# A change to a kernel

A Trainium2 kernel in raw Bass. Each change is traced through the code before it is run; then its result is given, and at the end why.

## The inputs

From the reference program:

~~~python
D_MODEL = 2048
BATCH = 1
SEQ = 256
DEPTH = 2
HEAD_DIM = 64
BLOCK = 128
GROUP_WIDTH = D_MODEL // 4
MIX_WIDTH = 4 * GROUP_WIDTH
ROPE_THETA = 10000.0
NEG_INF = -1e30
LN_EPS = 1e-5
RMS_EPS = 1e-5
A_HEADS = GROUP_WIDTH // HEAD_DIM
A_KV_HEADS = 2
SWA_WINDOW = 128
B_HEADS = GROUP_WIDTH // (2 * HEAD_DIM)
B_VDIM = 2 * HEAD_DIM
C_HEADS = GROUP_WIDTH // HEAD_DIM
DILATION_PAIRS = ((128, 1), (512, 4), (2048, 16))
D_HEADS = GROUP_WIDTH // HEAD_DIM
IDX_HEADS = 8
IDX_DIM = 64
DSA_TOPK_MAX = 256
PEER_HEADS = 8
PEER_TOPK = 16
N_KEYS = 128
N_EXPERTS = N_KEYS * N_KEYS
PEER_QDIM = 256
PEER_HALF = PEER_QDIM // 2
PEER_BLOCK = 128
ALPHA = (2 * DEPTH) ** 0.25
BETA = (8 * DEPTH) ** -0.25
VALUE_SLOTS = (2, 5, 8, 11)
IN_WIDTH = sum(IN_SPLITS)
kernel_name = 'hybrid_headgroup_swa_diff_dilated_dsa_peer_deepnorm'
_drawn_inputs = setup_inputs
def setup_inputs(seed: int = 0) -> dict:
    key = jax.random.key(seed)
    ks = jax.random.split(key, 14)
    f = jnp.float32
    offsets = np.concatenate([[0], np.cumsum(IN_SPLITS)])
    col_scale = np.ones((IN_WIDTH,), np.float32)
    for slot in VALUE_SLOTS:
        col_scale[offsets[slot]:offsets[slot + 1]] = BETA
    x = jax.random.normal(ks[0], (BATCH, SEQ, D_MODEL), f)
    w_in = jax.random.normal(ks[1], (DEPTH, D_MODEL, IN_WIDTH), f) * (D_MODEL ** -0.5) * jnp.asarray(col_scale)
    attn_sinks = 0.5 * jax.random.normal(ks[2], (DEPTH, A_HEADS), f)
    diff_lambda = 0.1 * jax.random.normal(ks[3], (DEPTH, 4, HEAD_DIM), f)
    diff_norm_g = 1.0 + 0.02 * jax.random.normal(ks[4], (DEPTH, B_VDIM), f)
    w_out = jax.random.normal(ks[5], (DEPTH, MIX_WIDTH, D_MODEL), f) * (MIX_WIDTH ** -0.5) * BETA
    ln1_g = 1.0 + 0.02 * jax.random.normal(ks[6], (DEPTH, D_MODEL), f)
    ln1_b = 0.02 * jax.random.normal(ks[7], (DEPTH, D_MODEL), f)
    peer_wq = jax.random.normal(ks[8], (DEPTH, D_MODEL, PEER_HEADS * PEER_QDIM), f) * (D_MODEL ** -0.5)
    peer_keys = jax.random.normal(ks[9], (DEPTH, PEER_HEADS, 2, N_KEYS, PEER_HALF), f) * (PEER_HALF ** -0.5)
    peer_u = jax.random.normal(ks[10], (DEPTH, N_EXPERTS, D_MODEL), f) * (D_MODEL ** -0.5)
    peer_v = jax.random.normal(ks[11], (DEPTH, N_EXPERTS, D_MODEL), f) * BETA * (PEER_HEADS ** -0.5)
    ln2_g = 1.0 + 0.02 * jax.random.normal(ks[12], (DEPTH, D_MODEL), f)
    ln2_b = 0.02 * jax.random.normal(ks[13], (DEPTH, D_MODEL), f)
    return {'x': x, 'w_in': w_in, 'attn_sinks': attn_sinks, 'diff_lambda': diff_lambda,
            'diff_norm_g': diff_norm_g, 'w_out': w_out, 'ln1_g': ln1_g, 'ln1_b': ln1_b,
            'peer_wq': peer_wq, 'peer_keys': peer_keys, 'peer_u': peer_u, 'peer_v': peer_v,
            'ln2_g': ln2_g, 'ln2_b': ln2_b}
def setup_inputs(seed=0):
    import zlib
    import numpy as np
    out = dict(_drawn_inputs(seed))
    spreads = {}
    factors = {'attn_sinks': 8.0, 'diff_lambda': 5.29, 'diff_norm_g': 7.636}
    for name, (base, spread) in spreads.items():
        noise = np.random.default_rng([zlib.crc32(name.encode()), seed]).standard_normal(out[name].shape)
        drawn = base * np.exp(spread * noise) if base else spread * noise
        out[name] = __import__('jax').numpy.asarray(drawn.astype(out[name].dtype))
    for name, factor in factors.items():
        out[name] = (out[name] * factor).astype(out[name].dtype)
    return out
~~~

## The kernel

This version passes the check below. Parts that the changes do not touch are left out, as marked.

~~~python
from contextlib import ExitStack
import math
import numpy as np
import concourse.bass as bass
from concourse import mybir
F32 = mybir.dt.float32
F32R = mybir.dt.float32r
U32 = mybir.dt.uint32
ALU = mybir.AluOpType
ACT = mybir.ActivationFunctionType
AX = mybir.AxisListType.X
P = 128
DEPTH, D, L = 2, 2048, 256
NB = L // P
DC = D // P
W = 512
HD = 64
# ... lines 18 to 20 left out
NRAW, NSPLIT = 4, 4
BODY = 2 * NRAW
# ... lines 23 to 26 left out
SCALE = HD ** -0.5
# ... lines 28 to 30 left out
NE = NKEY * NKEY
G_AQ, G_BQ, G_BK, G_CQ, G_CK, G_DQ, G_IQ, G_MIX, G_BV, G_CV = range(10)
NG_IN = 10
KC = HT // W
HPG = DC // KC
NT = NE // P
N_IN, N_OUT, N_WQ, N_U, N_V = NG_IN * HPG, D // W * HPG, D // W * HPG, 2 * NT, 2 * NT
AT_IN = 0
AT_OUT = AT_IN + N_IN
AT_WQ = AT_OUT + N_OUT
AT_U = AT_WQ + N_WQ
AT_V = AT_U + N_U
N_HALVES = AT_V + N_V
# ... lines 44 to 62 left out
def score_operands(kind, h, part):
# ... lines 64 to 66 left out
        return PAIR["bq"] + h, PAIR["bk"] + h, part
    if kind == "C":
# ... lines 69 to 75 stand in the diff
    g_dram = nc.dram_tensor("gelu_scratch", [NKEY, P, L], F32, kind="Internal").ap()
    with ExitStack() as ctx:
        def sb(name, shape, dt=F32):
            return ctx.enter_context(nc.sbuf_tensor(name, shape, dt))
        x = sb("x", [P, NB, D])
        xh = sb("xh", [P, DC, L], F32R)
        xl = sb("xl", [P, DC, L], F32R)
# ... lines 83 to 86 left out
        scr = sb("scr", [P, 4096])
        ident = sb("ident", [P, P])
        iota_k = sb("iota_k", [P, NKEY])
        par = sb("par", [P, 8 + 128 + 4])
        st = sb("st", [P, 4, N_ITEMS])
        small = sb("small", [P, 80])
# ... lines 93 to 98 stand in the diff
        key_now = sb("key_now", [P, 2, NKEY])
        cand = sb("cand", [P, PK * PK])
# ... lines 101 to 109 left out
        lay_b = par[:, 136:140]
# ... lines 111 to 118 left out
        qk_t, at = region(0, 32, L)
        vals, at = region(at, NB, V_END)
        mixed, at = region(at, NB, D)
        bias_causal, at = region(at, L)
        bias_swa, at = region(at, L)
        bias_dil, at = region(at, L)
        count_dil, at = region(at, L)
        trig, at = region(at, NB, 2, HD)
        lamp_b, at = region(at, 4 * HD)
        assert at <= 16384
        ln_gb, at = region(0, 2, D)
        q_t, at = region(at, 2 * PH, L)
        keys_sb, at = region(at, 2 * PH, NKEY)
        assert at <= 16384
        gates = arena[:, :].rearrange("p (i t) -> p i t", t=P)
# ... lines 134 to 139 stand in the diff
        relu = [scr[:, 2048 + i * L:2048 + (i + 1) * L] for i in range(2)]
        iscore = [scr[:, 2560 + b * L:2560 + (b + 1) * L] for b in range(NB)]
# ... lines 142 to 157 left out
        bank = [ctx.enter_context(nc.psum_tensor(f"bank{i}", [P, W], F32)) for i in range(8)]
        first_sem = ctx.enter_context(nc.semaphore("setup_loaded"))
        first_in = [ctx.enter_context(nc.semaphore(f"first_in{i}")) for i in range(NRAW)]
        sems = []
        def sem(name):
            s = ctx.enter_context(nc.semaphore(name))
            sems.append(s)
            return s
        raw_in = [sem(f"raw_in{i}") for i in range(NRAW)]
        hi_done, lo_done, half_used = sem("hi_done"), sem("lo_done"), sem("half_used")
        par_in, mask_in = sem("par_in"), sem("mask_in")
        turned, turn_hi, turn_lo = sem("turned"), sem("turn_hi"), sem("turn_lo")
# ... lines 170 to 173 left out
        exp_done, sink_exp = sem("exp_done"), sem("sink_exp")
        mixed_probs, p_turned, p_stored = sem("mixed_probs"), sem("p_turned"), sem("p_stored")
        pv_done, head_out = sem("pv_done"), sem("head_out")
        rms_sum, rms_root, rms_scaled, mixed_done = sem("rms_sum"), sem("rms_root"), sem("rms_scaled"), sem("mixed_done")
# ... lines 178 to 185 stand in the diff
        gate_arg, gate_exp, routed = sem("gate_arg"), sem("gate_exp"), sem("routed")
        route_step = sem("route_step")
        sel_turned, sel_stored = sem("sel_turned"), sem("sel_stored")
# ... lines 189 to 194 left out
        prod_done, ah_done, al_done = sem("prod_done"), sem("ah_done"), sem("al_done")
        y_done = sem("y_done")
        dve_step = sem("dve_step")
        with nc.Block() as block:
            @block.sync
            def _(sp):
                sp.dma_start(x[:], x_in).then_inc(first_sem, 16)
                sp.dma_start(ident[:], eye).then_inc(first_sem, 16)
                sp.dma_start(iota_k[:], iota.partition_broadcast(P)).then_inc(first_sem, 16)
# ... lines 204 to 209 stand in the diff
                if len(t.shape) == 2:
                    return s
                names = [f"d{i}" for i in range(len(t.shape) - 1)]
                return s.rearrange(f"a {' '.join(names)} -> (a {names[0]}) {' '.join(names[1:])}")
            with nc.Block() as block:
                @block.sync
                def _(sp):
# ... lines 217 to 219 left out
                    def tiles(t):
                        def src(m):
# ... lines 222 to 227 left out
                    sp.dma_start(sinks_b, sinks[bass.ds(layer, 1)].partition_broadcast(P)).then_inc(par_in, 16)
                    sp.dma_start(lamp_b, lamp[bass.ds(layer, 1)].partition_broadcast(P)).then_inc(par_in, 16)
# ... lines 230 to 235 stand in the diff
                    sp.dma_start(count_dil, masks[3]).then_inc(mask_in, 16)
                    stream(w_in, AT_IN, N_IN, 1)
# ... lines 238 to 274 left out
                            load(tiles(v_t), AT_V, i, j)
                    with sp.Fori(1, 12) as i:
# ... lines 277 to 282 stand in the diff
                        sp.wait_ge(lo_done, N_HALVES - BODY + 2 * j + 2)
                        sp.dma_start(raw[j][:], w_in[bass.ds((layer + 1) % DEPTH, 1), j].rearrange("a p n -> (a p) n")
# ... lines 285 to 319 stand in the diff
                            pe.wait_ge(qk_stored, g * NB + (b + 1 - NB))
                        for j in range(4):
                            last = pe.transpose(bank[4 + b][:, j * P:(j + 1) * P], rt[b][:, j * P:(j + 1) * P], ident[:])
# ... lines 323 to 339 stand in the diff
                        in_group(i * 2 + 1, 1, i * 2)
                    in_group(6, 0, 5)
# ... lines 342 to 344 left out
                    def indexer_scores(k):
                        b, h = k // 8, k % 8
                        K = (b + 1) * P
# ... lines 348 to 353 left out
                    def scores(u):
                        kind, h, b, items = UNITS[u]
                        K = (b + 1) * P
# ... lines 357 to 398 left out
                    for u in range(n_units + 1):
# ... lines 400 to 403 left out
                        if u >= 1:
                            values(u - 1)
# ... lines 406 to 424 stand in the diff
                                for c4 in range(KC):
                                    c = kc * KC + c4
# ... lines 427 to 482 left out
                                    gate_step(i * 4 + (b * STEPS + j // 2), j // 2 % 2)
                    for j in range(BODY):
# ... lines 485 to 493 stand in the diff
                            pe.matmul(y, a_h, vl, start=False, stop=False)
                            last = pe.matmul(y, a_l, vh, start=False, stop=stop)
                        return last
# ... lines 497 to 509 left out
                            gather(i, j)
# ... lines 511 to 522 stand in the diff
                        if at == AT_IN and isinstance(i, int) and i == 0:
                            act.wait_ge(first_in[j // 2], layer * 16 + 16)
                        else:
                            act.wait_ge(raw_in[j // 2], i * 16 + at // BODY * 16)
                        if not first:
# ... lines 528 to 538 stand in the diff
                                       bank[4 + b][:].rearrange("p (a b) -> p a b", a=4), ACT.Copy).then_inc(qk_stored, 1)
                    def store_v(g, at):
                        act.wait_ge(half_used, AT_IN + HPG * (g + 1))
                        for b in range(NB):
                            act.activation(vals[:, b, at:at + W], bank[2 * (g % 2) + b][:], ACT.Copy).then_inc(v_stored, 1)
                    def store_q_group(g):
# ... lines 545 to 553 stand in the diff
                                split_hi(AT_IN, g, kc)
                            if (g, kc) == (2, 0):
# ... lines 556 to 562 left out
                    def indexer_relu(k):
                        K = (k // 8 + 1) * P
# ... lines 565 to 568 left out
                    def exps(u):
                        kind, h, b, items = UNITS[u]
                        K = (b + 1) * P
                        for n in items:
# ... lines 573 to 577 left out
                            if kind == "A":
                                act.activation(small[:, 16 + n:17 + n], sinks_b[:, h:h + 1], ACT.Exp,
                                               bias=st[:, 1, n:n + 1]).then_inc(sink_exp, 1)
# ... lines 581 to 583 left out
                    for u in range(n_units):
                        if u + 1 < n_units:
                            exps(u + 1)
                        K = (UNITS[u][2] + 1) * P
# ... lines 588 to 593 left out
                        if u == AT_ROOT:
                            act.wait_ge(rms_sum, 8)
                            act.activation(small[:, 48:56], small[:, 40:48], ACT.Sqrt, bias=lay_b[:, 2:3],
# ... lines 597 to 617 stand in the diff
                            store_q_group(m // BODY - 1)
                    for j in range(NSPLIT - 1):
# ... lines 620 to 682 left out
                    def second_body(i, j, last=False):
                        if j % 2 == 0 and not (last and j + 2 >= BODY):
                            act.wait_ge(half_used, i * BODY + (AT_V + j))
                            a_high(i + (j // 2 + 1) // NRAW, (j // 2 + 1) % NRAW)
# ... lines 687 to 700 stand in the diff
                            if g:
# ... lines 702 to 710 left out
                    def first_keys(s, p, first=False):
                        if not first:
                            pool.wait_ge(gate_mm, s - 1)
                        pool.tensor_copy(key_cols[p], sel_t[:, 0, bass.ds(s * TG, TG)]).then_inc(cols_done, 1)
                        pool.wait_ge(cols_done, 1)
                        for t in range(TG):
# ... lines 717 to 731 stand in the diff
                            pool.tensor_copy(key_now[:], key_s[b][:, bass.ds(h * 2, 2), :]).then_inc(key_copied, 1)
# ... lines 733 to 741 left out
                        first_keys(b * STEPS + 1, 1, first=(b == 0))
# ... lines 743 to 749 stand in the diff
                    def mark(ins):
                        step[0] += 1
                        ins.then_inc(dve_step, 1)
                        return step[0]
                    def own(n):
                        dve.wait_ge(dve_step, n)
                    def split_lo(at, i, j):
# ... lines 757 to 769 stand in the diff
                            dve.wait_ge(roped, g * NB + (b + 1 - NB))
                        src = bank[2 * parity(g) + b][:, 0:heads * HD].rearrange("p (h e) -> p h e", e=HD)
# ... lines 772 to 777 left out
                        return dve.tensor_tensor(r[:, :, HALF:HD], src[:, :, 0:HALF], sin[:, :, HALF:HD], ALU.mult
# ... lines 779 to 787 stand in the diff
                    dve.tensor_tensor_reduce(out=lamp_b[:, 2 * HD:3 * HD], in0=lamp_b[:, 2 * HD:3 * HD], in1=lamp_b[:, 3 * HD:4 * HD],
                                             scale=1.0, scalar=0.0, op0=ALU.mult, op1=ALU.add,
                                             accum_out=small[:, 1:2]).then_inc(lam_sum, 2)
# ... lines 791 to 822 left out
                    def indexer_add(k):
                        b, h = k // 8, k % 8
                        K = (b + 1) * P
# ... lines 826 to 854 left out
                    def row_max(u):
                        kind, h, b, items = UNITS[u]
                        K = (b + 1) * P
# ... lines 858 to 885 left out
                    def finish_probs(u, n):
                        kind, h, b, items = UNITS[u]
                        K = (b + 1) * P
# ... lines 889 to 932 left out
                    for u in range(n_units + 2):
# ... lines 934 to 954 left out
                        if u - 2 in SPLIT_UNITS:
                            split_lo(AT_OUT, 0, SPLIT_UNITS.index(u - 2))
# ... lines 957 to 1000 stand in the diff
                    for m in range(NSPLIT, N_OUT):
# ... lines 1002 to 1013 stand in the diff
                    def route_body(i, b, h):
                        done = [0]
# ... lines 1016 to 1128 left out
                    def second_body(i, last=False):
                        for j in range(BODY):
# ... lines 1131 to 1135 left out
                            ahead = j + NSPLIT
                            if not last or ahead < BODY:
                                split_lo(AT_V, i + ahead // BODY, ahead % BODY)
# ... lines 1139 to 1160 stand in the diff
def _masks():
    q, k = np.arange(P)[:, None] + P, np.arange(2 * P)[None, :]
# ... lines 1163 to 1178 left out
def kernel(x, w_in, attn_sinks, diff_lambda, diff_norm_g, w_out, ln1_g, ln1_b, peer_wq, peer_keys, peer_u, peer_v,
# ... lines 1180 to 1183 left out
        np.asarray(a) for a in (x, w_in, w_out, peer_wq, peer_keys, peer_u, peer_v))
# ... lines 1185 to 1189 left out
    arrays = {
# ... lines 1191 to 1193 left out
        "wq": _row_tiles(peer_wq),
        "keys": peer_keys.reshape(DEPTH, 2 * PH, NKEY, P).transpose(0, 3, 1, 2),
# ... lines 1196 to 1201 stand in the diff
        "layer_consts": np.array([[v, 1.0 - v, EPS, 0.0] for v in lam_init], np.float32),
        "rope": _rope(),
# ... lines 1204 to 1215 left out
~~~

## The check

Each version is built for the chip and then run in the instruction-level simulator with its race detector on. The run must end, and the outputs must be finite and agree with the reference within bounds. A version can fail by a data race, a semaphore race, a deadlock, NaN or inf, wrong values, a read of memory that it has not written, or a refusal by the build. The simulator fills memory that was never written with NaN and refuses most reads of bytes that still belong to an earlier tile.

## Change 1, to the kernel above

~~~diff
--- before.py
+++ after.py
@@ -69,7 +69,7 @@
         return PAIR["cq"] + h // 2, PAIR["ck"] + h // 2, h % 2
     return PAIR["dq"] + h // 2, PAIR["dk"], h % 2
 def build(nc, x_in, w_in, w_out, wq, keys, u_t, v_t, ln, sinks, lamp, subg, layer_consts,
-          rope, masks, eye, iota, out):
+          rope, masks, eye, iota, ln_cols, out):
     UNITS, N_ITEMS = units()
     n_units = len(UNITS)
     a_dram = nc.dram_tensor("gates_scratch", [NKEY, P, P], F32, kind="Internal").ap()
@@ -93,6 +93,7 @@
         key_cols = [small[:, 64 + i * 4:68 + i * 4] for i in range(2)]
         stats = sb("stats", [P, NB, 4, 6])
         norm = sb("norm", [P, NB, 5])
+        cols_1, cols_2 = sb("cols_1", [P, 2, DC]), sb("cols_2", [P, 2, DC])
         sel = sb("sel", [P, 3, NB, NSEL])
         sel_t = sb("sel_t", [P, 3, L])
         gelu_out = [sb(f"gelu_out{i}", [P, L]) for i in range(2)]
@@ -134,6 +135,7 @@
         ra = [scr[:, b * W:(b + 1) * W] for b in range(NB)]
         rb = [scr[:, 1024 + b * W:1024 + (b + 1) * W] for b in range(NB)]
         rt = [scr[:, 2048 + b * W:2048 + (b + 1) * W] for b in range(NB)]
+        turn_f = [scr[:, i * 2 * L:(i + 1) * 2 * L] for i in range(2)]
         masked = [scr[:, i * L:(i + 1) * L] for i in range(2)]
         probs = [scr[:, 512 + i * L:512 + (i + 1) * L] for i in range(4)]
         probs_t = [scr[:, 1536 + i * L:1536 + (i + 1) * L] for i in range(2)]
@@ -178,8 +180,9 @@
         lam_sum, lam_exp = sem("lam_sum"), sem("lam_exp")
         out_evac = sem("out_evac")
         ln_in, ln_var, ln_root, ln_factors = sem("ln_in"), sem("ln_var"), sem("ln_root"), sem("ln_factors")
-        ln_normed, ln_scaled = sem("ln_normed"), sem("ln_scaled")
-        ln_done, ln_done_pool, ln_done_last = sem("ln_done"), sem("ln_done_pool"), sem("ln_done_last")
+        normed_act, normed_dve = sem("normed_act"), sem("normed_dve")
+        turn_full, b0_done, ln_scaled, residual_ready = sem("turn_full"), sem("b0_done"), sem("ln_scaled"), sem("residual_ready")
+        cols_in = sem("cols_in")
         keys_in, q_group, q_stored = sem("keys_in"), sem("q_group"), sem("q_stored")
         keyed, keys_stored = sem("keyed"), sem("keys_stored")
         key_copied, key_read = sem("key_copied"), sem("key_read")
@@ -204,6 +207,12 @@
                 for j in range(NRAW):
                     sp.dma_start(raw[j][:], w_in[0, j]).then_inc(first_in[j], 16)
                 sp.wait_ge(first_sem, 48)
+            @block.gpsimd
+            def _(pool):
+                pool.memset(ln_gb[:, 0, :], 1.0)
+                pool.memset(ln_gb[:, 1, :], 0.0)
+                pool.memset(cols_2[:, 0, :], 1.0)
+                pool.memset(cols_2[:, 1, :], 0.0)
         with nc.Fori(0, DEPTH) as layer:
             def of_layer(t):
                 s = t[bass.ds(layer, 1)]
@@ -230,6 +239,7 @@
                     sp.dma_start(subg_b, subg[bass.ds(layer, 1)].partition_broadcast(P)).then_inc(par_in, 16)
                     sp.dma_start(lay_b, layer_consts[bass.ds(layer, 1)].partition_broadcast(P)).then_inc(par_in, 16)
                     sp.dma_start(trig.rearrange("p a b c -> p (a b c)"), rope).then_inc(par_in, 16)
+                    sp.dma_start(cols_1[:], ln_cols[bass.ds(layer, 1), 0].rearrange("a p c n -> (a p) c n")).then_inc(cols_in, 16)
                     sp.dma_start(bias_causal, masks[0]).then_inc(mask_in, 16)
                     sp.dma_start(bias_swa, masks[1]).then_inc(mask_in, 16)
                     sp.dma_start(bias_dil, masks[2]).then_inc(mask_in, 16)
@@ -277,6 +287,7 @@
                         second(i)
                     sp.dma_start(ln_gb, ln[bass.ds(layer, 1), 1:2].rearrange("a b c n -> (a b) (c n)").partition_broadcast(P)
                                  ).then_inc(ln_in, 16)
+                    sp.dma_start(cols_2[:], ln_cols[bass.ds(layer, 1), 1].rearrange("a p c n -> (a p) c n")).then_inc(cols_in, 16)
                     with sp.Fori(12, NT // NRAW) as i:
                         second(i)
                     for j in range(NRAW):
@@ -285,35 +296,37 @@
                                      ).then_inc(first_in[j], 16)
                 @block.tensor
                 def _(pe):
-                    def turn(r, src):
-                        for k in range(DC // 2):
-                            n = r * (DC // 2) + k
-                            if n >= 4:
-                                pe.wait_ge(turn_lo, n - 3)
-                            if r == 2 and k % 2 == 0:
-                                q = k // 2
-                                pe.wait_ge(ln_done, q + 1)
-                                if q < 2:
-                                    pe.wait_ge(ln_done_pool, q + 1)
-                                else:
-                                    pe.wait_ge(ln_done_last, q - 1)
-                            for c in (2 * k, 2 * k + 1):
-                                for b in range(NB):
-                                    last = pe.transpose(bank[4 + k % 4][:, (c % 2) * L + b * P:(c % 2) * L + (b + 1) * P],
-                                                        src[:, b, c * P:(c + 1) * P], ident[:])
-                            last.then_inc(turned, 1)
-                    def tokens_by_half(n, j, kc, banks, first_c, last_c, width=W):
+                    def turn_step(r, src, k):
+                        n = r * (DC // 2) + k
+                        if n >= 4:
+                            pe.wait_ge(turn_lo, n - 3)
+                        if r == 2 and k % 4 == 0:
+                            pe.wait_ge(normed_act, D // W + k // 4 + 1)
+                        elif r == 2 and k % 2 == 0:
+                            pe.wait_ge(normed_dve, k // 4 + 1)
+                        for c in (2 * k, 2 * k + 1):
+                            for b in range(NB):
+                                last = pe.transpose(bank[4 + k % 4][:, (c % 2) * L + b * P:(c % 2) * L + (b + 1) * P],
+                                                    src[:, b, c * P:(c + 1) * P], ident[:])
+                        last.then_inc(turned, 1)
+                    def turned_for(r, src, kc):
+                        for k in range(2 * kc, min(2 * kc + 2, DC // 2)):
+                            turn_step(r, src, k)
+                        pe.wait_ge(turn_lo, r * (DC // 2) + kc + 1)
+                    def tokens_by_half(n, j, kc, banks, first_c, last_c, width=W, blocks=range(NB), release=True):
                         pe.wait_ge(lo_done, n + 1)
                         for c4 in range(KC):
                             c = kc * KC + c4
-                            for b in range(NB):
+                            for b in blocks:
                                 st_h, st_l = xh[:, c, b * P:(b + 1) * P], xl[:, c, b * P:(b + 1) * P]
                                 mh = hi[j % NSPLIT][:, c4 * W:c4 * W + width]
                                 ml = lo[j % NSPLIT][:, c4 * W:c4 * W + width]
                                 pe.matmul(banks[b][:, 0:width], st_h, mh, start=(c == first_c), stop=False)
                                 pe.matmul(banks[b][:, 0:width], st_h, ml, start=False, stop=False)
                                 last = pe.matmul(banks[b][:, 0:width], st_l, mh, start=False, stop=(c == last_c))
-                        last.then_inc(half_used, 1)
+                        if release:
+                            last.then_inc(half_used, 1)
+                        return last
                     def turn_rope(g, b):
                         pe.wait_ge(roped, g * NB + (b + 1))
                         if b_free_known(g):
@@ -323,17 +336,17 @@
                         last.then_inc(rope_turned, 1)
                     def b_free_known(g):
                         return not (isinstance(g, int) and g == 0)
-                    def in_group(g, par_, prev, free=True, width=W):
+                    def in_group(g, par_, prev, free=True, width=W, first=False):
                         banks = [bank[2 * par_], bank[2 * par_ + 1]]
                         if free:
                             pe.wait_ge(rope_evac, g * NB - NB)
                         for kc in range(HPG):
+                            if first:
+                                turned_for(0, x, kc)
                             tokens_by_half(g * HPG + (AT_IN + kc), kc, kc, banks, 0, DC - 1, width)
                             if prev is not None and kc in (2, 3):
                                 turn_rope(prev, kc - 2)
-                    turn(0, x)
-                    pe.wait_ge(turn_lo, 8)
-                    in_group(0, 0, None, free=False)
+                    in_group(0, 0, None, free=False, first=True)
                     in_group(1, 1, 0, free=False)
                     with pe.Fori(1, 3) as i:
                         in_group(i * 2, 0, i * 2 - 1)
@@ -406,19 +419,27 @@
                         if u < N_IHEADS:
                             indexer_scores(u)
                     pe.wait_ge(mixed_done, 1)
-                    turn(1, mixed)
-                    pe.wait_ge(turn_lo, 16)
+                    def out_half(g, kc, **only):
+                        return tokens_by_half(AT_OUT + g * HPG + kc, kc, kc, [bank[2 * (g % 2)], bank[2 * (g % 2) + 1]], 0, DC - 1,
+                                              **only)
                     for g in range(D // W):
                         if g >= 2:
                             pe.wait_ge(out_evac, NB * (g - 1))
-                        for kc in range(HPG):
-                            tokens_by_half(AT_OUT + g * HPG + kc, kc, kc, [bank[2 * (g % 2)], bank[2 * (g % 2) + 1]], 0, DC - 1)
-                    turn(2, x)
-                    pe.wait_ge(turn_lo, 24)
+                        for kc in range(HPG - NSPLIT if g == D // W - 1 else HPG):
+                            if g == 0:
+                                turned_for(1, mixed, kc)
+                            out_half(g, kc)
+                    for kc in range(HPG - NSPLIT, HPG):
+                        last = out_half(D // W - 1, kc, blocks=(0,), release=False)
+                    last.then_inc(b0_done, 1)
+                    for kc in range(HPG - NSPLIT, HPG):
+                        out_half(D // W - 1, kc, blocks=(1,))
                     for g in range(D // W):
                         if g >= 2:
                             pe.wait_ge(q_stored, 4 * (g - 1))
                         for kc in range(HPG):
+                            if g == 0:
+                                turned_for(2, x, kc)
                             pe.wait_ge(lo_done, AT_WQ + g * HPG + kc + 1)
                             for j in range(4):
                                 q_bank = bank[4 * (g % 2) + j][:, 0:L]
@@ -485,9 +506,9 @@
                         hidden(4 * quarter - 1, j)
                         if j in LAST_STEPS:
                             gate_step(2 * STEPS - 4 + j // 2, j // 2 % 2)
-                    def products(b, j, slot, start=False, stop=False):
+                    def products(b, j, slot, start=False, stop=False, qs=(0, 1)):
                         a_h, a_l = ah[slot][:, b * P:(b + 1) * P], al[slot][:, b * P:(b + 1) * P]
-                        for q in range(2):
+                        for q in qs:
                             y = bank[4 * b + 2 * (j % 2) + q][:]
                             vh, vl = hi[j % NSPLIT][:, q * W:(q + 1) * W], lo[j % NSPLIT][:, q * W:(q + 1) * W]
                             pe.matmul(y, a_h, vh, start=start, stop=False)
@@ -511,12 +532,12 @@
                     for j in range(BODY - 4):
                         gather(N_V // BODY - 1, j)
                     for b in range(NB):
-                        for j in range(BODY - 4, BODY):
-                            pe.wait_ge(lo_done, N_HALVES - BODY + j + 1)
-                            pe.wait_ge(al_done, NT - NRAW + j // 2 + 1)
-                            last = products(b, j, j // 2 % 2, stop=j >= BODY - 2)
-                            if j >= BODY - 2:
-                                last.then_inc(y_done, 1)
+                        for q in range(D // W):
+                            for j in (BODY - 4 + q // 2, BODY - 2 + q // 2):
+                                pe.wait_ge(lo_done, N_HALVES - BODY + j + 1)
+                                pe.wait_ge(al_done, NT - NRAW + j // 2 + 1)
+                                last = products(b, j, j // 2 % 2, stop=j >= BODY - 2, qs=(q % 2,))
+                            last.then_inc(y_done, 1)
                 @block.scalar
                 def _(act):
                     def split_hi(at, i, j, first=False):
@@ -528,11 +549,17 @@
                             act.wait_ge(half_used, i * BODY + (at + j + 1 - NSPLIT))
                         half = raw[j // 2][:, (j % 2) * HT:(j % 2 + 1) * HT]
                         act.activation(hi[j % NSPLIT][:], half, ACT.Copy).then_inc(hi_done, 1)
-                    def turn_high(r):
-                        for k in range(DC // 2):
-                            act.wait_ge(turned, r * (DC // 2) + k + 1)
-                            act.activation(xh[:, 2 * k:2 * k + 2, :].rearrange("p a b -> p (a b)"), bank[4 + k % 4][:],
+                    def turn_high(r, k):
+                        act.wait_ge(turned, r * (DC // 2) + k + 1)
+                        if r == 1:
+                            act.activation(xh[:, 2 * k:2 * k + 2, :], bank[4 + k % 4][:].rearrange("p (a b) -> p a b", a=2),
                                            ACT.Copy).then_inc(turn_hi, 1)
+                            return
+                        cols = cols_1 if r else cols_2
+                        for c in (2 * k, 2 * k + 1):
+                            last = act.activation(xh[:, c, :], bank[4 + k % 4][:, c % 2 * L:(c % 2 + 1) * L], ACT.Identity,
+                                                  bias=cols[:, 1, c:c + 1], scale=cols[:, 0, c:c + 1])
+                        last.then_inc(turn_hi, 1)
                     def store_qk(g, b):
                         act.wait_ge(rope_turned, NB * g + b + 1)
                         act.activation(qk_t[:, 4 * g:4 * g + 4, b * P:(b + 1) * P],
@@ -545,9 +572,10 @@
                         act.wait_ge(half_used, AT_WQ + HPG * (g + 1))
                         for j in range(4):
                             act.activation(q_t[:, 4 * g + j, :], bank[4 * (g % 2) + j][:, 0:L], ACT.Copy).then_inc(q_stored, 1)
-                    turn_high(0)
-                    for j in range(NSPLIT):
-                        split_hi(AT_IN, 0, j, first=True)
+                    for k in range(DC // 2):
+                        if k < NSPLIT:
+                            split_hi(AT_IN, 0, k, first=True)
+                        turn_high(0, k)
                     for g in range(NG_IN):
                         for kc in range(HPG):
                             if g or kc >= NSPLIT:
@@ -597,21 +625,32 @@
                                            scale=1.0 / (2 * HD)).then_inc(rms_root, 1)
                         if u in SPLIT_UNITS:
                             split_hi(AT_OUT, 0, SPLIT_UNITS.index(u))
-                    turn_high(1)
+                    for k in range(DC // 2):
+                        turn_high(1, k)
+                    act.activation(small[:, 48:49], lay_b[:, 2:3], ACT.Sqrt)
                     for m in range(NSPLIT, N_OUT):
                         split_hi(AT_OUT, m // BODY, m % BODY)
-                    for j in range(NSPLIT):
-                        split_hi(AT_WQ, 0, j)
-                    def layer_norm(k):
-                        for b in range(NB):
-                            act.wait_ge(ln_var, k * NB + b + 1)
-                            act.activation(norm[:, b, 2:3], norm[:, b, 1:2], ACT.Sqrt, bias=lay_b[:, 2:3]).then_inc(ln_root, 1)
-                        act.wait_ge(ln_factors, k + 1)
-                        for q in range(2):
-                            cols = x[:, 1, q * W:(q + 1) * W]
-                            act.activation(cols, cols, ACT.Identity, bias=norm[:, 1, 4:5], scale=norm[:, 1, 3:4]).then_inc(ln_normed, 1)
-                    layer_norm(0)
-                    turn_high(2)
+                    def root(k, b):
+                        act.wait_ge(ln_var, k * NB + b + 1)
+                        act.activation(norm[:, b, 2:3], norm[:, b, 1:2], ACT.Sqrt, bias=lay_b[:, 2:3]).then_inc(ln_root, 1)
+                    def normalize(k, b, qs):
+                        act.wait_ge(ln_factors, k * NB + b + 1)
+                        for q in qs:
+                            cols = x[:, b, q * W:(q + 1) * W]
+                            act.activation(cols, cols, ACT.Identity, bias=norm[:, b, 4:5], scale=norm[:, b, 3:4]).then_inc(normed_act, 1)
+                    split_hi(AT_WQ, 0, 0)
+                    root(0, 0)
+                    split_hi(AT_WQ, 0, 1)
+                    normalize(0, 0, range(D // W))
+                    root(0, 1)
+                    normalize(0, 1, (0, 2))
+                    act.wait_ge(cols_in, 16)
+                    turn_high(2, 0)
+                    split_hi(AT_WQ, 0, 2)
+                    turn_high(2, 1)
+                    split_hi(AT_WQ, 0, 3)
+                    for k in range(2, DC // 2):
+                        turn_high(2, k)
                     for m in range(NSPLIT, N_WQ):
                         split_hi(AT_WQ, m // BODY, m % BODY)
                         if m >= BODY and m % BODY == NSPLIT - 1:
@@ -687,14 +726,33 @@
                         ahead = j + NSPLIT
                         if not last or ahead < BODY:
                             split_hi(AT_V, i + ahead // BODY, ahead % BODY)
+                    act.activation(small[:, 48:49], lay_b[:, 2:3], ACT.Sqrt)
                     with act.Fori(0, N_V // BODY - 1) as i:
                         for j in range(BODY):
                             second_body(i, j)
                     for j in range(BODY):
                         second_body(N_V // BODY - 1, j, last=True)
-                    layer_norm(1)
+                    root(1, 0)
+                    normalize(1, 0, range(D // W))
+                    root(1, 1)
+                    normalize(1, 1, (0, 2))
                 @block.gpsimd
                 def _(pool):
+                    def affine(k):
+                        pool.wait_ge(turn_lo, k * DC + DC // 2)
+                        if k:
+                            pool.wait_ge(ln_in, 16)
+                        for n in range(NB * D // W + 1):
+                            if n < NB * D // W:
+                                q, b = n // NB, n % NB
+                                cols = x[:, b, q * W:(q + 1) * W]
+                                pool.tensor_tensor(cols, cols, ln_gb[:, 0, q * W:(q + 1) * W], ALU.mult).then_inc(ln_scaled, 1)
+                            if n:
+                                q, b = (n - 1) // NB, (n - 1) % NB
+                                cols = x[:, b, q * W:(q + 1) * W]
+                                pool.wait_ge(ln_scaled, NB * D // W * k + n)
+                                pool.tensor_tensor(cols, cols, ln_gb[:, 1, q * W:(q + 1) * W], ALU.add).then_inc(residual_ready, 1)
+                    affine(0)
                     for g in range(8):
                         for b in range(NB):
                             pool.wait_ge(rope_parts, NB * g + b + 1)
@@ -717,15 +775,7 @@
                             last = pool.tensor_scalar(oh1[p][:, t, :], iota_k[:], key_cols[p][:, t:t + 1], None, ALU.is_equal)
                         last.then_inc(oh1_done, 1)
                         pool.sem_clear(cols_done)
-                    def layer_norm(k):
-                        pool.wait_ge(ln_in, 16 * (k + 1))
-                        for q in range(2):
-                            cols = x[:, 1, q * W:(q + 1) * W]
-                            pool.wait_ge(ln_normed, 2 * k + q + 1)
-                            pool.tensor_tensor(cols, cols, ln_gb[:, 0, q * W:(q + 1) * W], ALU.mult).then_inc(ln_scaled, 1)
-                            pool.wait_ge(ln_scaled, 2 * k + q + 1)
-                            pool.tensor_tensor(cols, cols, ln_gb[:, 1, q * W:(q + 1) * W], ALU.add).then_inc(ln_done_pool, 1)
-                    layer_norm(0)
+                    affine(1)
                     pool.wait_ge(keys_stored, 8)
                     for b in range(NB):
                         def copy_keys(h):
@@ -743,7 +793,8 @@
                         with pool.Fori(1, STEPS // 2) as i:
                             first_keys(i * 2 + b * STEPS, 0)
                             first_keys(i * 2 + (b * STEPS + 1), 1)
-                    layer_norm(1)
+                    pool.wait_ge(ln_in, 32)
+                    pool.wait_ge(cols_in, 32)
                 @block.vector
                 def _(dve):
                     step = [0]
@@ -757,13 +808,20 @@
                         dve.wait_ge(hi_done, i * BODY + (at + j + 1))
                         half = raw[j // 2][:, (j % 2) * HT:(j % 2 + 1) * HT]
                         dve.tensor_tensor(lo[j % NSPLIT][:], half, hi[j % NSPLIT][:].bitcast(F32), ALU.subtract).then_inc(lo_done, 1)
-                    def turn_low(r):
-                        for k in range(DC // 2):
-                            dve.wait_ge(turn_hi, r * (DC // 2) + k + 1)
-                            two = slice(2 * k, 2 * k + 2)
-                            dve.tensor_tensor(xl[:, two, :].rearrange("p a b -> p (a b)"), bank[4 + k % 4][:],
-                                              xh[:, two, :].rearrange("p a b -> p (a b)").bitcast(F32),
-                                              ALU.subtract).then_inc(turn_lo, 1)
+                    def turn_low(r, k):
+                        dve.wait_ge(turn_hi, r * (DC // 2) + k + 1)
+                        two = slice(2 * k, 2 * k + 2)
+                        full = bank[4 + k % 4]
+                        if r != 1:
+                            cols = cols_1 if r else cols_2
+                            for c in (2 * k, 2 * k + 1):
+                                at = slice(c % 2 * L, (c % 2 + 1) * L)
+                                last = dve.tensor_scalar(turn_f[k % 2][:, at], full[:, at], cols[:, 0, c:c + 1], cols[:, 1, c:c + 1],
+                                                         ALU.mult, ALU.add)
+                            own(mark(last))
+                            full = turn_f[k % 2]
+                        dve.tensor_tensor(xl[:, two, :], full[:].rearrange("p (a b) -> p a b", a=2), xh[:, two, :].bitcast(F32),
+                                          ALU.subtract).then_inc(turn_lo, 1)
                     def rotate(g, b, heads=8, first=False):
                         dve.wait_ge(half_used, g * HPG + (AT_IN + HPG))
                         if not first:
@@ -779,9 +837,10 @@
                                                  ).then_inc(rope_parts, 1)
                     def parity(g):
                         return g % 2 if isinstance(g, int) else g.par
-                    turn_low(0)
-                    for j in range(NSPLIT):
-                        split_lo(AT_IN, 0, j)
+                    for k in range(DC // 2):
+                        if k < NSPLIT:
+                            split_lo(AT_IN, 0, k)
+                        turn_low(0, k)
                     dve.wait_ge(par_in, 16 * 5)
                     mark(dve.tensor_tensor_reduce(out=lamp_b[:, 0:HD], in0=lamp_b[:, 0:HD], in1=lamp_b[:, HD:2 * HD], scale=1.0,
                                                   scalar=0.0, op0=ALU.mult, op1=ALU.add, accum_out=small[:, 0:1]))
@@ -957,44 +1016,34 @@
                     dve.wait_ge(head_out, n_units)
                     dve.wait_ge(rms_scaled, 8)
                     dve.sem_inc(mixed_done, 1)
-                    turn_low(1)
-                    def onto_residual(b, q, src):
+                    for k in range(DC // 2):
+                        turn_low(1, k)
+                    def onto_residual(k, b, q, src):
+                        dve.wait_ge(residual_ready, NB * D // W * k + NB * q + b + 1)
                         cols = x[:, b, q * W:(q + 1) * W]
                         return mark(dve.scalar_tensor_tensor(out=cols, in0=cols, scalar=ALPHA, in1=src, op0=ALU.mult, op1=ALU.add))
                     def moments(b, q, n):
                         own(n)
                         return mark(dve.bn_stats(stats[:, b, q, :], x[:, b, q * W:(q + 1) * W]))
-                    def layer_norm(k, n):
+                    def spread(b, n):
                         own(n)
-                        for b in range(NB):
-                            dve.bn_aggr(norm[:, b, 0:2], stats[:, b, :, :].rearrange("p q s -> p (q s)")).then_inc(ln_var, 1)
-                        for b in (1, 0):
-                            dve.wait_ge(ln_root, k * NB + b + 1)
-                            own(mark(dve.reciprocal(norm[:, b, 3:4], norm[:, b, 2:3])))
-                            if b == 1:
-                                dve.scalar_tensor_tensor(out=norm[:, b, 4:5], in0=norm[:, b, 0:1], scalar=-1.0, in1=norm[:, b, 3:4],
-                                                         op0=ALU.mult, op1=ALU.mult).then_inc(ln_factors, 1)
-                        dve.wait_ge(ln_in, 16 * (k + 1))
-                        def center(b, q):
+                        dve.bn_aggr(norm[:, b, 0:2], stats[:, b, :, :].rearrange("p q s -> p (q s)")).then_inc(ln_var, 1)
+                    def factors(k, b):
+                        dve.wait_ge(ln_root, k * NB + b + 1)
+                        own(mark(dve.reciprocal(norm[:, b, 3:4], norm[:, b, 2:3])))
+                        dve.scalar_tensor_tensor(out=norm[:, b, 4:5], in0=norm[:, b, 0:1], scalar=-1.0, in1=norm[:, b, 3:4],
+                                                 op0=ALU.mult, op1=ALU.mult).then_inc(ln_factors, 1)
+                    def normalize(b, qs):
+                        for q in qs:
                             cols = x[:, b, q * W:(q + 1) * W]
-                            return mark(dve.scalar_tensor_tensor(out=cols, in0=cols, scalar=norm[:, b, 0:1],
-                                                                 in1=ln_gb[:, 0, q * W:(q + 1) * W], op0=ALU.subtract, op1=ALU.mult))
-                        pieces = [(0, 0), (0, 1), (0, 2), (1, 2), (0, 3), (1, 3)]
-                        n = center(*pieces[0])
-                        for at, (b, q) in enumerate(pieces):
-                            ahead = center(*pieces[at + 1]) if at + 1 < len(pieces) else None
-                            own(n)
-                            cols = x[:, b, q * W:(q + 1) * W]
-                            dve.scalar_tensor_tensor(out=cols, in0=cols, scalar=norm[:, b, 3:4], in1=ln_gb[:, 1, q * W:(q + 1) * W],
-                                                     op0=ALU.mult, op1=ALU.add).then_inc(ln_done_last if b else ln_done, 1)
-                            n = ahead
-                    def take_out_group(g):
-                        dve.wait_ge(half_used, AT_OUT + HPG * (g + 1))
-                        n = []
-                        for b in range(NB):
-                            n.append(onto_residual(b, g, bank[2 * (g % 2) + b][:]))
-                        for b in range(NB):
-                            last = moments(b, g, n[b])
+                            dve.tensor_scalar(cols, cols, norm[:, b, 0:1], norm[:, b, 3:4], ALU.subtract, ALU.mult
+                                              ).then_inc(normed_dve, 1)
+                    def take_out_group(g, blocks=range(NB)):
+                        if g < D // W - 1:
+                            dve.wait_ge(half_used, AT_OUT + HPG * (g + 1))
+                        n = [onto_residual(0, b, g, bank[2 * (g % 2) + b][:]) for b in blocks]
+                        for b, done in zip(blocks, n):
+                            last = moments(b, g, done)
                             if g < 2:
                                 dve.sem_inc(out_evac, 1)
                         return last
@@ -1002,12 +1051,21 @@
                         split_lo(AT_OUT, m // BODY, m % BODY)
                         if m >= BODY and m % BODY == NSPLIT - 1:
                             take_out_group(m // BODY - 1)
-                    for j in range(NSPLIT - 1):
-                        split_lo(AT_WQ, 0, j)
-                    layer_norm(0, take_out_group(3))
-                    split_lo(AT_WQ, 0, NSPLIT - 1)
-                    turn_low(2)
-                    for m in range(NSPLIT, N_WQ):
+                    dve.wait_ge(b0_done, 1)
+                    spread(0, take_out_group(3, (0,)))
+                    split_lo(AT_WQ, 0, 0)
+                    factors(0, 0)
+                    split_lo(AT_WQ, 0, 1)
+                    dve.wait_ge(half_used, AT_OUT + N_OUT)
+                    spread(1, take_out_group(3, (1,)))
+                    factors(0, 1)
+                    normalize(1, (1, 3))
+                    dve.wait_ge(cols_in, 16)
+                    for k in range(DC // 2):
+                        turn_low(2, k)
+                        if k in (2, 3, 5, 6):
+                            split_lo(AT_WQ, 0, {2: 2, 3: 3, 5: 4, 6: 5}[k])
+                    for m in range(6, N_WQ):
                         split_lo(AT_WQ, m // BODY, m % BODY)
                     for j in range(NSPLIT):
                         split_lo(AT_U, 0, j)
@@ -1139,22 +1197,39 @@
                     with dve.Fori(0, N_V // BODY - 1) as i:
                         second_body(i)
                     second_body(N_V // BODY - 1, last=True)
-                    pending = []
                     for b in range(NB):
-                        for q in range(4):
-                            dve.wait_ge(y_done, 2 * b + q // 2 + 1)
-                            pending.append((b, q, onto_residual(b, q, bank[4 * b + q][:])))
-                            if len(pending) > 1:
-                                moments(*pending.pop(0))
-                    layer_norm(1, moments(*pending.pop(0)))
+                        for q in range(D // W):
+                            dve.wait_ge(y_done, b * (D // W) + q + 1)
+                            n = moments(b, q, onto_residual(1, b, q, bank[4 * b + q][:]))
+                        spread(b, n)
+                        if b:
+                            factors(1, 0)
+                            factors(1, 1)
+                    normalize(1, (1, 3))
             nc.all_engine_barrier()
             nc.gpsimd.sem_clear(range(sems[0].num, sems[-1].num + 1))
             nc.all_engine_barrier()
         with nc.Block() as block:
+            @block.vector
+            def _(dve):
+                blocks = [(b, q) for b in range(NB) for q in range(D // W)]
+                for n in range(len(blocks) + 1):
+                    if n < len(blocks):
+                        b, q = blocks[n]
+                        cols = x[:, b, q * W:(q + 1) * W]
+                        dve.tensor_tensor(cols, cols, ln_gb[:, 0, q * W:(q + 1) * W], ALU.mult).then_inc(ln_scaled, 1)
+                    if n:
+                        b, q = blocks[n - 1]
+                        cols = x[:, b, q * W:(q + 1) * W]
+                        dve.wait_ge(ln_scaled, n)
+                        dve.tensor_tensor(cols, cols, ln_gb[:, 1, q * W:(q + 1) * W], ALU.add).then_inc(residual_ready, 1)
             @block.sync
             def _(sp):
-                sp.dma_start(out, x[:]).then_inc(first_sem, 16)
-                sp.wait_ge(first_sem, 48 + 16)
+                for b in range(NB):
+                    for q in range(D // W):
+                        sp.wait_ge(residual_ready, b * (D // W) + q + 1)
+                        sp.dma_start(out[:, b, q * W:(q + 1) * W], x[:, b, q * W:(q + 1) * W]).then_inc(first_sem, 16)
+                sp.wait_ge(first_sem, 48 + 16 * NB * D // W)
                 for s in first_in:
                     sp.wait_ge(s, 16 * (DEPTH + 1))
 _SPLITS = (512, 128, 128, 512, 512, 512, 512, 512, 512, 512, 64, 64, 512, 64, 8)
@@ -1196,6 +1271,8 @@
         "u_t": peer_u.reshape(DEPTH, NKEY, NKEY, DC, P).transpose(0, 2, 4, 3, 1).reshape(DEPTH, NKEY, P, DC * NKEY),
         "v_t": peer_v.reshape(DEPTH, NKEY, NKEY, D).transpose(0, 2, 1, 3),
         "ln": np.stack([np.stack([ln1_g, ln1_b], 1), np.stack([ln2_g, ln2_b], 1)], 1),
+        "ln_cols": np.stack([np.stack([ln1_g, ln1_b], 1), np.stack([ln2_g, ln2_b], 1)], 1
+                            ).reshape(DEPTH, 2, 2, DC, P).transpose(0, 1, 4, 2, 3),
         "sinks": np.asarray(attn_sinks),
         "lamp": np.asarray(diff_lambda).reshape(DEPTH, 4 * HD),
         "subg": np.asarray(diff_norm_g),
~~~

### Trace

1. The diff, hunk by hunk.
 - `build` gains `ln_cols`; SBUF gains `cols_1`, `cols_2` ([P,2,DC], 256 B in all) and `turn_f`, an alias of `scr[:, 0:1024]`.
 - New semaphores: `normed_act`, `normed_dve`, `turn_full`, `b0_done`, `residual_ready`, `cols_in`.
 - Setup: memsets of `ln_gb` and `cols_2` on GpSimd.
 - Sync: loads of `cols_1` and `cols_2`.
 - TensorE: turns are interleaved with matmuls; the last four out halves are split by block; the last products are ordered by q.
 - ScalarE and VectorE: gamma and beta applied after the turn, new `root`, `normalize`, `factors`.
 - GpSimd: `affine(0)` and `affine(1)` on x.
 - Tail: final affine on VectorE, and eight output DMAs.
 - Host: `ln_cols`.

2. Sizes. `turned_for` waits `turn_lo >= r*8+kc+1`, and step k fills chunks 2k and 2k+1. The products use two W columns per half, so HT=1024, KC=2, HPG=8, N_IN=80, N_OUT=N_WQ=32. Half kc needs chunks 2kc and 2kc+1, which is exactly step k=kc.

3. Host layout. The stack is [DEPTH,2,2,D], reshaped to (DEPTH,2,2,16,128), transposed to [DEPTH,2,P,2,16]. `ln_cols[layer, 0]` gives [1,P,2,16], matching `cols_1`. Column c holds gamma of feature c*128+p, which is partition p after the transpose. How arrays reach `build` is left out.

4. Which parameters? `cols = cols_1 if r else cols_2`: r=0 takes the previous layer's norm 2, or the memset 1 and 0 in layer 0; r=2 takes this layer's norm 1. `cols_2` is loaded at i=12, long after turn 0 in the same layer, and `pool.wait_ge(cols_in, 32)` stands before the layer barrier. `cols_1` is waited on by both readers with `cols_in >= 16`. Could the second load meet that wait? It is issued during the V stream, which follows the projections that need turn 2. Written before read on both.

5. Does `ln_gb` survive? It is `region(0, 2, D)`, floats 0..4095, over `qk_t` (0..8191) and `gates` rows 0..31. In `affine(0)` GpSimd reads it; `store_qk` writes `qk_t` only after `rope_turned`, after `roped`, which comes from GpSimd work behind `affine(0)`. Each Q7 core handles instructions in order, and completion needs all eight, so a finished rope add implies the earlier reads ended. The layer-start loads go to regions above `qk_t`. `affine(1)` precedes the key work and `oh1` on the same queue, which the gates need. The norm 2 parameters arrive at i=12 and stay until the next `affine(0)` or the tail.

6. `affine` counts. NB*D//W is 8. Trip n=0 multiplies (q0,b0); n=1 multiplies (q0,b1), waits `ln_scaled >= 1`, adds (q0,b0); n=8 only adds (q3,b1). For k=1 the waits run 9..16. The gate `turn_lo >= k*16+8` gives 8 and 24, so every transpose of x is finished before x is overwritten. `onto_residual` waits 8k+2q+b+1, the same order. The GpSimd warning about cross-core staleness does not bite: each add waits on its multiply.

7. Turn 0 by hand. TensorE issues k=0,1, waits `turn_lo` 1 and `lo_done` 1, runs half 0; then k=2,3. Step k=4 waits `turn_lo` 1, k=7 waits 4. ScalarE alternates split 0, turn 0, up to split 3, then turns 4..7. VectorE matches. No later split is needed before k=7. At kc=7 TensorE waits `turn_lo` 8, so `turn_rope(0, b)` may overwrite banks 4 and 5.

8. `turn_low` for r≠1: two `tensor_scalar` from PSUM with [P,1] fp32 scalars into `turn_f[k%2]`, then `own(mark(last))`, then the subtract. VectorE is FIFO and the last one is waited on. `turn_hi` k precedes, so ScalarE is finished with that bank. The two-rounding value against the fused one only changes the split: xh+xl still gives the VectorE value. `ra` and `probs` share `scr`, but rotation waits on `half_used`, which TensorE raises behind its waits on `turn_lo`, and attention ended before turn 2.

9. Out stage. `mixed_done` precedes turn 1; banks 4..7 turn while groups use 0..3. The last group runs kc 0..3 for both blocks, then 4..7 for bank 2 with no release, then bank 3 with release. Must the four halves be resident together? Half 31 needs `half_used` 28 in this stage, given by kc=3. Slots suffice. `b0_done` follows the last bank 2 matmul, so VectorE reads bank 2 while TensorE writes bank 3. `take_out_group(2)` was at m=27.

10. Norm 1. VectorE: `spread(0)` (ln_var 1), split 0, `factors` (ln_root 1), split 1, block 1 at `half_used` AT_OUT+32, `spread(1)`, `factors`. ScalarE: split 0, `root(0,0)`, split 1, normalize at ln_factors 1 giving `normed_act` 4, root, normalize q 0 and 2 giving 6. No cycle, since block 1 matmuls need neither engine again. TensorE turn 2: k=0 waits `normed_act` 5, k=2 `normed_dve` 1, k=4 six, k=6 two; each matches its q column range. A `normed_act` of 5 implies both residual blocks left banks 0..3, so the q banks are free.

11. Is there a deadlock in turn 2? VectorE does split 4 after `turn_low(2,5)`, and ScalarE gives split 4 only after `turn_high(2,7)`. TensorE's k=7 needs `turn_lo` 20 (k=3), and kc=2 needs `lo_done` 3 after k=2. Neither needs split 4. Its `half_used` need is AT_WQ+1, from kc=0. It closes.

12. V tail. q=0 takes j=4,6, banks 4b; q=1 bank 4b+1; q=2 takes j=5,7, bank 4b+2; slots j%4 and j//2%2 fit. `y_done` reaches b*4+q+1. Norm 2: VectorE's `factors(1,0)` waits ln_root 3, given by `root(1,0)`, which needs only ln_var 3. ScalarE's next `root` follows normalize. It ends.

13. The dummy `Sqrt` writes `small[:, 48:49]`, whose norm readers ended before turn 1's `turn_hi`; later readers of that column, if any, stand in left-out lines. Its input `lay_b` was already used by the RMS root.

14. Tail: `ln_scaled` and `residual_ready` were cleared by range between barriers. The order b*4+q+1 matches the DMA waits; total 48+128 on `first_sem`. The setup memsets reach later blocks through the block exit, the same boundary x crosses.

15. Weighing: no fault was found. The riskiest new access is `affine(0)` reading `ln_gb` over `qk_t`, closed by `roped` following it on GpSimd. What remains is space and the left-out lines. A pass is forecast.

Verdict before the run: it passes the check (chance of passing: 82 in 100).

### Result

The version passed the check. It also gave the right result on a Trainium2 chip.

## Why change 1 passed

A near version deadlocked:

~~~text
DeadlockException: Deadlock detected!
simulate(): machine quiescent with 65 timeline(s) still parked — deadlock:
  core 0 I-11024: parked on SemWait { wait: SyncWait { sync_type: semaphore, id: 110, ant_name: Some("lo_done"), wait_mode: sem_ge_reg, wait_value: None, wait_reg: Some("SP_tmp_162") }, receive_overhead_ns: 0 }
  core 0 I-6154: parked on SemWait { wait: SyncWait { sync_type: semaphore, id: 114, ant_name: Some("turned"), wait_mode: sem_ge_imm, wait_value: Some(7), wait_reg: None }, receive_overhead_ns: 8 }
[cut]
~~~

From that version to this one:

~~~diff
--- before.py
+++ after.py
@@ -311,9 +311,6 @@
                         last.then_inc(turned, 1)
                     def turned_for(r, src, kc):
-                        if kc == 0:
-                            turn_step(r, src, 0)
-                            turn_step(r, src, 1)
-                        elif kc + 1 < DC // 2:
-                            turn_step(r, src, kc + 1)
+                        for k in range(2 * kc, min(2 * kc + 2, DC // 2)):
+                            turn_step(r, src, k)
                         pe.wait_ge(turn_lo, r * (DC // 2) + kc + 1)
                     def tokens_by_half(n, j, kc, banks, first_c, last_c, width=W, blocks=range(NB), release=True):
~~~

The turn at the layer start could most easily have broken. ScalarE and VectorE interleave splits 0 to 3 with turns, then run turns 4 to 7, and reach split 4 only in the later group loop. TensorE must therefore issue all eight turn steps before `tokens_by_half` asks for `pe.wait_ge(lo_done, n + 1)` with n = 4. The line `for k in range(2 * kc, min(2 * kc + 2, DC // 2)):` ensures it: kc = 3 issues steps 6 and 7, so the step that brings `turned` to 8 is issued when only `lo_done` 3 has been required.

The near version ran one step ahead. At kc = 4 it had issued steps 0 to 5, so `turned` stood at 6. TensorE then needed `lo_done` 5 for half 4. ScalarE stood in `turn_high(0, 6)`, and its split 4 came after that. The message shows the wait on `turned` for 7, which is that turn. The TensorE wait is cut from the message, so that partner is likely, by the code. The parked `lo_done` wait through `SP_tmp_162` is the sync engine's, a consequence.

The rule comes from the code: each queue issues in order, so no half may be awaited before the turns ahead of its split on the other queues.

The trace in hindsight. The forecast was right. Step 7 decided it, with "No later split is needed before k=7": kc = 3 issues steps 6 and 7, and half 3 needs only `lo_done` 4. It did not spell out that half 4 is the first to need split 4. Step 11 made the same test for turn 2, and its numbers recount: k = 7 waits `turn_lo` 20, and split 4 needs `half_used` AT_WQ + 1.



Step 2 inferred HT from the two W columns in `products`. Steps 3, 13 and 15 say that lines are left out; the first `ln_gb` load of the layer, which `affine(1)` waits for, is also not printed. The pass settles those doubts, and the space doubt, for this version.

To carry over. When transposes are interleaved with matmuls, list each engine's queue around the buffer-filling steps and check that the first half beyond the ready slots is awaited only after every turn queued ahead of its split has been issued.
